# A change to a kernel

A Trainium2 kernel in Tile. Each change is traced through the code before it is run; then its result is given, and at the end why.

## The inputs

From the reference program:

~~~python
D_MODEL = 1024
BATCH = 1
SEQ = 4096
DEPTH = 1
D_G = D_MODEL // 4
N_GROUPS = 5
D_MIX = N_GROUPS * D_G
N_SUB = 4
HEAD_DIM = D_G // N_SUB
CONV_A = 3
CONV_D = 31
CHUNK = 128
POOL_WINDOWS = (2, 4, 8, 16)
MEM_LEN = 256
LN_EPS = 1e-5
DEEPNORM_ALPHA = (2.0 * DEPTH) ** 0.25
DEEPNORM_BETA = (8.0 * DEPTH) ** -0.25
SPLIT_SIZES = (D_G, D_G, D_G, D_G, D_G, D_G, D_G, D_G, D_G, D_MIX)
D_IN = sum(SPLIT_SIZES)
SPLIT_OFFSETS = tuple(int(o) for o in np.cumsum(SPLIT_SIZES)[:-1])
kernel_name = "hybrid_parallel_conv_sgu_pool_conformer_memxattn"
_drawn_inputs = setup_inputs
def setup_inputs(seed: int = 0) -> dict:
    key = jax.random.key(seed)
    ks = jax.random.split(key, 20)
    L = DEPTH
    def nrm(k, shape, scale):
        return jax.random.normal(k, shape, jnp.float32) * scale
    return {
        "x": nrm(ks[0], (BATCH, SEQ, D_MODEL), 1.0),
        "mem": nrm(ks[1], (BATCH, MEM_LEN, D_MODEL), 1.0),
        "w_in": nrm(ks[2], (L, D_MODEL, D_IN), D_MODEL ** -0.5),
        "conv_a_w": nrm(ks[3], (L, CONV_A, D_G), CONV_A ** -0.5),
        "sg_ln_g": 1.0 + nrm(ks[4], (L, D_G), 0.05),
        "sg_ln_b": nrm(ks[5], (L, D_G), 0.05),
        "sg_w": nrm(ks[6], (L, N_SUB, CHUNK, CHUNK), CHUNK ** -0.5),
        "sg_b": 1.0 + nrm(ks[7], (L, N_SUB, CHUNK), 0.1),
        "pool_w": nrm(ks[8], (L, N_SUB, HEAD_DIM, HEAD_DIM), HEAD_DIM ** -0.5),
        "pool_scale": 1.0 + nrm(ks[9], (L, D_G), 0.1),
        "cc_dw_w": nrm(ks[10], (L, CONV_D, D_G), CONV_D ** -0.5),
        "cc_dw_b": nrm(ks[11], (L, D_G), 0.02),
        "cc_ln_g": 1.0 + nrm(ks[12], (L, D_G), 0.05),
        "cc_ln_b": nrm(ks[13], (L, D_G), 0.05),
        "cc_pw_w": nrm(ks[14], (L, D_G, D_G), D_G ** -0.5),
        "w_kv": nrm(ks[15], (L, D_MODEL, 2 * D_G), D_MODEL ** -0.5),
        "w_out": nrm(ks[16], (L, D_MIX, D_MODEL), D_MIX ** -0.5 * DEEPNORM_BETA),
        "ln_g": 1.0 + nrm(ks[17], (L, D_MODEL), 0.05),
        "ln_b": nrm(ks[18], (L, D_MODEL), 0.05),
    }
def setup_inputs(seed=0):
    import zlib
    import numpy as np
    out = dict(_drawn_inputs(seed))
    spreads = {}
    factors = {'mem': 4.291,
     'sg_ln_g': 51.263,
     'sg_ln_b': 44.727,
     'sg_b': 33.235,
     'pool_scale': 22.829,
     'cc_dw_b': 8.0,
     'cc_ln_g': 33.556,
     'cc_ln_b': 30.047,
     'w_kv': 4.183}
    for name, (base, spread) in spreads.items():
        noise = np.random.default_rng([zlib.crc32(name.encode()), seed]).standard_normal(out[name].shape)
        drawn = base * np.exp(spread * noise) if base else spread * noise
        out[name] = __import__('jax').numpy.asarray(drawn.astype(out[name].dtype))
    for name, factor in factors.items():
        out[name] = (out[name] * factor).astype(out[name].dtype)
    return out
~~~

## The kernel

This version passes the check below.

~~~python
import math
from contextlib import ExitStack
import numpy as np
import concourse.bass as bass
import concourse.tile as tile
from concourse import mybir
from concourse.masks import make_identity
from concourse._compat import with_exitstack
F32 = mybir.dt.float32
F32R = mybir.dt.float32r
I32 = mybir.dt.int32
AF = mybir.ActivationFunctionType
ALU = mybir.AluOpType
AX = mybir.AxisListType
P = 128
SEQ = 4096
DM = 1024
NK = DM // P
T = 512
NB = SEQ // T
NC4 = T // P
DG = 256
DMIX = 1280
NKO = DMIX // P
EPS = 1e-5
ALPHA = 2.0 ** 0.25
TAPS = 31
HALO = 30
CH = 16
GC0 = math.sqrt(2.0 / math.pi)
GC1 = 0.044715
M_XA, M_BA, M_CA, M_U, M_V, M_XC, M_DA, M_DG, M_Q = (0, 2, 4, 6, 8, 10, 12, 14, 16)
M_GA, M_GB, M_GC, M_GD, M_GE = (18, 20, 22, 24, 26)
@with_exitstack
def trunk(ctx, tc, a, out):
    nc = tc.nc
    cp = ctx.enter_context(tc.tile_pool(name="cp", bufs=1))
    wp = ctx.enter_context(tc.tile_pool(name="wp", bufs=20))
    xp = ctx.enter_context(tc.tile_pool(name="xp", bufs=11))
    rp = ctx.enter_context(tc.tile_pool(name="rp", bufs=3))
    tp = ctx.enter_context(tc.tile_pool(name="tp", bufs=4))
    sp = ctx.enter_context(tc.tile_pool(name="sp", bufs=4))
    pm = ctx.enter_context(tc.tile_pool(name="pm", bufs=4, space=bass.MemoryType.PSUM))
    pa = ctx.enter_context(tc.tile_pool(name="pa", bufs=4, space=bass.MemoryType.PSUM))
    dp = ctx.enter_context(tc.tile_pool(name="dp", bufs=1, space=bass.MemoryType.DRAM))
    uid = [0]
    def nm(s):
        uid[0] += 1
        return f"{s}_{uid[0]}"
    SLOTS = {"din": 4, "acc": 3, "ln": 4, "gd": 4, "th": 2, "c": 6, "k": 8, "q": 2}
    def tt(tag):
        n = T + 32 if tag in ("din", "c") else T
        return tp.tile([P, n], F32, tag=tag, name=nm(tag), bufs=SLOTS[tag])
    def const(shape, src=None, dt=F32):
        t = cp.tile(shape, dt, name=nm("c"), tag=nm("ct"))
        if src is not None:
            nc.sync.dma_start(out=t, in_=src)
        return t
    def bank(pool, tag):
        return pool.tile([P, T], F32, tag=tag, name=nm(tag))
    def split(src, pool, tag):
        shape = list(src.shape)
        hi = pool.tile(shape, F32R, tag=tag, name=nm("hi"))
        lo = pool.tile(shape, F32R, tag=tag, name=nm("lo"))
        split_to(hi, lo, src)
        return hi, lo
    def split_to(hi, lo, src):
        nc.scalar.copy(out=hi, in_=src)
        nc.vector.tensor_tensor(out=lo, in0=src, in1=hi.bitcast(F32), op=ALU.subtract)
    def rstd_of(dst, var, n, eps):
        x = sp.tile([P, n], F32, tag="nx", name=nm("nx"))
        nc.vector.tensor_scalar(out=x, in0=var, scalar1=float(eps), scalar2=None, op0=ALU.add)
        y = sp.tile([P, n], F32, tag="ny", name=nm("ny"))
        nc.vector.tensor_scalar(out=y.bitcast(I32), in0=x.bitcast(I32), scalar1=-0.5, scalar2=float(0x5F3759DF),
                                op0=ALU.mult, op1=ALU.add)
        for it in range(3):
            s = sp.tile([P, n], F32, tag="na", name=nm("na"))
            nc.vector.tensor_tensor(out=s, in0=y, in1=y, op=ALU.mult)
            b = sp.tile([P, n], F32, tag="nb", name=nm("nb"))
            nc.vector.scalar_tensor_tensor(out=b, in0=s, scalar=-0.5, in1=x, op0=ALU.mult, op1=ALU.mult)
            z = dst if it == 2 else sp.tile([P, n], F32, tag="ny", name=nm("ny"))
            nc.vector.scalar_tensor_tensor(out=z, in0=b, scalar=1.5, in1=y, op0=ALU.add, op1=ALU.mult)
            y = z
    def load_w(m):
        raw = rp.tile([P, NK, P], F32, tag="raw", name=nm("wraw"))
        nc.sync.dma_start(out=raw, in_=a["w_in"][m])
        return split(raw, wp, "w")
    def load_x(b):
        his, los = [], []
        for k in range(0, NK, 2):
            raw = rp.tile([P, 2, T], F32, tag="raw", name=nm("xraw"))
            nc.sync.dma_start(out=raw, in_=a["xT"][:, k:k + 2, b * T:(b + 1) * T])
            hi, lo = split(raw, xp, "x")
            his += [hi[:, 0], hi[:, 1]]
            los += [lo[:, 0], lo[:, 1]]
        return his, los
    def inproj(w, x):
        whi, wlo = w
        xhi, xlo = x
        ps = bank(pm, "mm")
        for k in range(NK):
            nc.tensor.matmul(out=ps, lhsT=whi[:, k], rhs=xlo[k], start=(k == 0), stop=False)
            nc.tensor.matmul(out=ps, lhsT=wlo[:, k], rhs=xhi[k], start=False, stop=False)
            nc.tensor.matmul(out=ps, lhsT=whi[:, k], rhs=xhi[k], start=False, stop=(k == NK - 1))
        return ps
    h = [dp.tile([NKO, P, T], F32, tag=f"h{b}", name=f"h{b}") for b in range(NB)]
    ident = const([P, P])
    make_identity(nc, ident)
    def load_first():
        raw = rp.tile([P, NK, P], F32, tag="raw", name=nm("wraw"))
        w = [wp.tile([P, NK, P], F32R, tag="w", name=nm("w")) for _ in range(2)]
        his, los = [], []
        def half(k4):
            sl = slice(k4, k4 + 4)
            nc.sync.dma_start(out=raw[:, sl], in_=a["w_in"][M_DG, :, sl])
            split_to(w[0][:, sl], w[1][:, sl], raw[:, sl])
        half(0)
        for k in range(NK):
            if k == 4:
                half(4)
            if k % 2 == 0:
                hi, lo = (xp.tile([P, 2, T], F32R, tag="x", name=nm("x")) for _ in range(2))
            xr = tt("k" if k < 6 else "q")
            nc.sync.dma_start(out=xr, in_=a["xT"][:, k, :T])
            his.append(hi[:, k % 2])
            los.append(lo[:, k % 2])
            split_to(his[k], los[k], xr)
        return tuple(w), (his, los)
    PH_DA = [M_DG, M_DA, M_DG + 1, M_DA + 1, M_GD, M_GD + 1, M_XA, M_CA, M_BA, M_GA]
    PH_EB = [M_Q, M_V, M_V + 1, M_Q + 1, M_GE, M_U, M_GE + 1, M_U + 1, M_GB, M_GB + 1]
    PH_AC = [M_XA + 1, M_CA + 1, M_BA + 1, M_GA + 1, M_GC, M_GC + 1]
    def start(phase, early):
        w = {m: load_w(m) for m in phase[:early]}
        x = load_x(0)
        w.update((m, load_w(m)) for m in phase[early:])
        return w, x
    def start_first(phase):
        w0, x = load_first()
        return {phase[0]: w0, **{m: load_w(m) for m in phase[1:]}}, x
    at_start = start_first(PH_DA)
    dww = const([P, 2, TAPS], a["dw_w"])
    caw = const([P, 2, 3], a["conv_a"])
    dwb1 = const([P, 2], a["dw_b"])
    dwb = const([P, 2])
    nc.vector.tensor_scalar(out=dwb, in0=dwb1, scalar1=2.0, scalar2=None, op0=ALU.mult)
    dlg = const([P, 2], a["cc_g"])
    dlb = const([P, 2], a["cc_b"])
    wpw0, wpw1, wpw2 = (tt("k").rearrange("p (k n) -> p k n", k=2) for _ in range(3))
    nc.sync.dma_start(out=wpw0, in_=a["pw"])
    wpw = wpw1.bitcast(F32R), wpw2.bitcast(F32R)
    split_to(*wpw, wpw0)
    cmask = const([P, 2], a["pool_mask"])
    cinv = const([P, 2], a["pool_inv"])
    ccnt = const([P, 2, CH], a["pool_cnt"])
    def pool_weights():
        bd = tt("c")[:, :2 * P].rearrange("p (i c) -> p i c", i=2)
        nc.vector.memset(bd, 0.0)
        for g in range(4):
            i, j = divmod(g, 2)
            nc.sync.dma_start(out=bd[64 * j:64 * j + 64, i, 64 * j:64 * j + 64], in_=a["pool_w"][g])
        sc = tt("c")[:, :DG]
        nc.sync.dma_start(out=sc, in_=a["pool_scale"])
        res = []
        for i in range(2):
            wt = rp.tile([P, NK, P], F32, tag="raw", name=nm("wct"))
            nc.sync.dma_start(out=wt, in_=a["w_cT"][i])
            wf = rp.tile([P, NK, P], F32, tag="raw", name=nm("wcf"))
            for k4 in range(0, NK, 4):
                ps = bank(pa, "ax").rearrange("p (k c) -> p k c", k=4)
                for k in range(4):
                    nc.tensor.matmul(out=ps[:, k], lhsT=wt[:, k4 + k], rhs=bd[:, i], start=True, stop=True)
                nc.vector.tensor_tensor(
                    out=wf[:, k4:k4 + 4], in0=ps,
                    in1=sc[:, None, P * i:P * i + P].broadcast_to([P, 4, P]), op=ALU.mult)
            res.append(split(wf, wp, "w"))
        return res
    halo = {}
    def keep(key, src):
        t = sp.tile([P, src.shape[1]], F32, tag=f"h{key[0]}", name=nm("hl"))
        nc.gpsimd.tensor_copy(out=t, in_=src)
        halo[key] = t
    def begin(b, key, dst):
        if b == 0:
            nc.gpsimd.memset(dst, 0.0)
        else:
            nc.gpsimd.tensor_copy(out=dst, in_=halo[key])
    def d_in(b, i, w, x):
        pg = inproj(w[M_DG + i], x)
        th = tt("th")
        nc.scalar.activation(out=th[:, :T], in_=pg, func=AF.Tanh, scale=0.5)
        pd = inproj(w[M_DA + i], x)
        din = tt("din")
        begin(b, ("d", i), din[:, :HALO])
        nc.vector.scalar_tensor_tensor(out=din[:, HALO:HALO + T], in0=th[:, :T], scalar=1.0, in1=pd,
                                       op0=ALU.add, op1=ALU.mult)
        keep(("d", i), din[:, T:T + HALO])
        return din
    def d_conv(din, i):
        acc = tt("acc")[:, :T]
        nc.scalar.activation(out=acc, in_=din[:, 0:T], func=AF.Identity, bias=dwb[:, i:i + 1],
                             scale=dww[:, i, 0:1])
        for k in range(1, TAPS):
            nc.vector.scalar_tensor_tensor(out=acc, in0=din[:, k:k + T], scalar=dww[:, i, k:k + 1],
                                           in1=acc, op0=ALU.mult, op1=ALU.add)
        return acc
    def gate(ps, tag):
        g = tt(tag)[:, :T]
        nc.scalar.activation(out=g, in_=ps, func=AF.Silu)
        return g
    def pooling(b, i, w, x):
        px = inproj(w[M_XC + i], x)
        xw = tt("c")
        begin(b, ("c", i), xw[:, :CH])
        nc.scalar.copy(out=xw[:, CH:CH + T], in_=px)
        keep(("c", i), xw[:, T:T + CH])
        s = xw
        shifts = (1, 2) if i == 0 else (1, 2, 4, 8)
        need = sum(shifts)
        end = CH + T
        for n, d in enumerate(shifts):
            need -= d
            st = CH - need
            r = tt("c")
            if n == len(shifts) - 1:
                nc.vector.scalar_tensor_tensor(out=r[:, st:end], in0=s[:, st - d:end - d],
                                               scalar=cmask[:, i:i + 1], in1=s[:, st:end],
                                               op0=ALU.mult, op1=ALU.add)
            else:
                nc.vector.tensor_tensor(out=r[:, st:end], in0=s[:, st:end], in1=s[:, st - d:end - d],
                                        op=ALU.add)
            s = r
        y = tt("c")[:, :T]
        nc.vector.scalar_tensor_tensor(out=y, in0=s[:, CH:end], scalar=cinv[:, i:i + 1],
                                       in1=xw[:, CH:end], op0=ALU.mult, op1=ALU.subtract)
        if b == 0:
            q = tt("c")
            nc.vector.tensor_tensor(out=q[:, :CH], in0=s[:, CH:2 * CH], in1=ccnt[:, i], op=ALU.mult)
            nc.vector.tensor_tensor(out=y[:, :CH], in0=q[:, :CH], in1=xw[:, CH:2 * CH], op=ALU.subtract)
        g = gate(inproj(w[M_GC + i], x), "c")
        nc.vector.tensor_tensor(out=y, in0=y, in1=g, op=ALU.mult)
        nc.sync.dma_start(out=h[b][4 + i], in_=y)
    def stats(toks):
        mv = sp.tile([P, NC4, 2], F32, tag="mv", name=nm("mv"))
        for c in range(NC4):
            st = sp.tile([P, 6], F32, tag="st", name=nm("st"))
            nc.vector.bn_stats(out=st, in_=toks[c])
            nc.vector.bn_aggr(out=mv[:, c], in_=st)
        rs = sp.tile([P, NC4], F32, tag="rs", name=nm("rs"))
        rstd_of(rs, mv[:, :, 1], NC4, 4.0 * EPS)
        return mv, rs
    def token_norm(srcs):
        toks = []
        for c2 in range(2):
            ps = bank(pa, "ax").rearrange("p (c n) -> p c n", c=2)
            for c in range(2):
                for i in range(2):
                    nc.tensor.transpose(out=ps[:, c, P * i:P * i + P],
                                        in_=srcs[i][:, (2 * c2 + c) * P:(2 * c2 + c + 1) * P], identity=ident)
                toks.append(ps[:, c])
        mv, rs = stats(toks)
        nb = sp.tile([P, NC4], F32, tag="nmr", name=nm("nmr"))
        nc.vector.scalar_tensor_tensor(out=nb, in0=mv[:, :, 0], scalar=-1.0, in1=rs, op0=ALU.mult, op1=ALU.mult)
        norms = []
        for c in range(NC4):
            if c % 2 == 0:
                n = tt("ln")[:, :T].rearrange("p (c n) -> p c n", c=2)
            nc.scalar.activation(out=n[:, c % 2], in_=toks[c], func=AF.Identity, bias=nb[:, c:c + 1],
                                 scale=rs[:, c:c + 1])
            norms.append(n[:, c % 2])
        return norms
    def d_act(norms):
        zs = []
        for i in range(2):
            ps = bank(pa, "ax")
            for c in range(NC4):
                nc.tensor.transpose(out=ps[:, P * c:P * c + P], in_=norms[c][:, P * i:P * i + P],
                                    identity=ident)
            z = tt("ln")[:, :T]
            nc.scalar.activation(out=z, in_=ps, func=AF.Silu, bias=dlb[:, i:i + 1], scale=dlg[:, i:i + 1])
            zhi, zlo = (tt("c")[:, :T].bitcast(F32R) for _ in range(2))
            nc.scalar.copy(out=zhi, in_=z)
            nc.gpsimd.tensor_tensor(out=zlo, in0=z, in1=zhi.bitcast(F32), op=ALU.subtract)
            zs.append((zhi, zlo))
        return zs
    def d_out(b, zs, gd):
        whi, wlo = wpw
        for i in range(2):
            ps = bank(pa, "ax")
            sl = slice(P * i, P * i + P)
            for k in range(2):
                zhi, zlo = zs[k]
                nc.tensor.matmul(out=ps, lhsT=wlo[:, k, sl], rhs=zhi, start=(k == 0), stop=False)
                nc.tensor.matmul(out=ps, lhsT=whi[:, k, sl], rhs=zhi, start=False, stop=False)
                nc.tensor.matmul(out=ps, lhsT=whi[:, k, sl], rhs=zlo, start=False, stop=(k == 1))
            y = tt("ln")[:, :T]
            nc.vector.tensor_tensor(out=y, in0=ps, in1=gd[i], op=ALU.mult)
            nc.sync.dma_start(out=h[b][6 + i], in_=y)
    sgg = const([P, 2])
    def setup_eb():
        k1, k2 = ([tt("k").rearrange("p (j m) -> p j m", j=2).bitcast(F32R) for _ in range(2)] for _ in range(2))
        vm = tt("k")[:, :T].rearrange("p (i m) -> p i m", i=2)
        wT = tt("k")[:, :T].rearrange("p (h t) -> p h t", h=4)
        sgc = tt("k")[:, :DG].rearrange("p (i t) -> p i t", i=2)
        pk = [bank(pa, "ax") for _ in range(2)]
        pv = [bank(pa, "ax") for _ in range(2)]
        for k in range(NK):
            wk = tt("c")[:, :T]
            nc.sync.dma_start(out=wk, in_=a["w_kv"][k])
            mt = tt("c")[:, :256]
            nc.sync.dma_start(out=mt, in_=a["memT"][k])
            for i in range(2):
                nc.tensor.matmul(out=pk[i][:, :256], lhsT=wk[:, P * i:P * i + P], rhs=mt,
                                 start=(k == 0), stop=(k == NK - 1))
                nc.tensor.matmul(out=pv[i][:, :256], lhsT=mt[:, P * i:P * i + P], rhs=wk[:, 256:512],
                                 start=(k == 0), stop=(k == NK - 1))
        for i in range(2):
            nc.vector.memset(k2[i][64:].bitcast(F32), 0.0)
            for j in range(2):
                src = pk[i][64 * j:64 * j + 64, :256]
                for d in (0, 64):
                    nc.scalar.mul(out=k1[i][d:d + 64, j], in_=src, mul=0.125)
                nc.vector.scalar_tensor_tensor(out=k2[i][:64, j], in0=src, scalar=0.125,
                                               in1=k1[i][:64, j].bitcast(F32), op0=ALU.mult, op1=ALU.subtract)
            nc.scalar.mul(out=vm[:, i], in_=pv[i][:, :256], mul=0.5)
        raw = tt("c")[:, :T].rearrange("p (h t) -> p h t", h=4)
        nc.sync.dma_start(out=raw, in_=a["sg_wT"])
        nc.gpsimd.affine_select(out=wT, in_=raw, pattern=[[0, 4], [1, P]], compare_op=ALU.is_ge, fill=0.0,
                                base=0, channel_multiplier=-1)
        g0 = sp.tile([P, 2], F32, tag="g0", name="g0")
        nc.sync.dma_start(out=g0, in_=a["sg_g"])
        nc.vector.tensor_scalar(out=sgg, in0=g0, scalar1=0.25, scalar2=None, op0=ALU.mult)
        bb = tt("c")[:, :DG]
        nc.sync.dma_start(out=bb, in_=a["sg_b_bc"])
        bs = tt("c")[:, :DG].rearrange("p (i t) -> p i t", i=2)
        nc.sync.dma_start(out=bs, in_=a["sg_bs"])
        ps = bank(pa, "ax")
        for i in range(2):
            for j in range(2):
                g = 2 * i + j
                nc.tensor.matmul(out=ps[64 * j:64 * j + 64, P * i:P * i + P], lhsT=bb[:, 64 * g:64 * g + 64],
                                 rhs=wT[:, g], start=True, stop=True)
        s = tt("c")[:, :DG].rearrange("p (i t) -> p i t", i=2)
        nc.vector.tensor_tensor(out=s, in0=ps[:, :DG].rearrange("p (i t) -> p i t", i=2), in1=bs, op=ALU.add)
        nc.vector.tensor_scalar(out=sgc, in0=s, scalar1=0.25, scalar2=None, op0=ALU.mult)
        return (k1, k2), vm, wT, sgc
    def gelu2(ps):
        sq = tt("th")[:, :T]
        nc.scalar.activation(out=sq, in_=ps, func=AF.Square)
        z = tt("th")[:, :T]
        nc.vector.scalar_tensor_tensor(out=z, in0=sq, scalar=1.0 / GC1, in1=ps, op0=ALU.add, op1=ALU.mult)
        t = tt("th")[:, :T]
        nc.scalar.activation(out=t, in_=z, func=AF.Tanh, scale=GC0 * GC1)
        r = tt("din")[:, :T]
        nc.vector.scalar_tensor_tensor(out=r, in0=t, scalar=1.0, in1=ps, op0=ALU.add, op1=ALU.mult)
        return r
    def silu2(ps):
        t = tt("th")[:, :T]
        nc.scalar.activation(out=t, in_=ps, func=AF.Tanh, scale=0.5)
        r = tt("gd")[:, :T]
        nc.vector.scalar_tensor_tensor(out=r, in0=t, scalar=1.0, in1=ps, op0=ALU.add, op1=ALU.mult)
        return r
    def queries(i, w, x):
        pq = inproj(w[M_Q + i], x)
        qs = []
        for j in range(2):
            q = tt("q").bitcast(F32R)
            src = pq[64 * j:64 * j + 64]
            nc.scalar.copy(out=q[:64], in_=src)
            nc.vector.tensor_tensor(out=q[64:], in0=src, in1=q[:64].bitcast(F32), op=ALU.subtract)
            qs.append(q)
        return qs
    def softmax(i, qs, kk):
        pn = [[None] * NC4 for _ in range(2)]
        for c2 in range(2):
            sc = [bank(pa, "ax").rearrange("p (c m) -> p c m", c=2) for _ in range(2)]
            for c in range(2):
                t0 = (2 * c2 + c) * P
                for j in range(2):
                    for r, k in enumerate(kk):
                        nc.tensor.matmul(out=sc[j][:, c], lhsT=qs[j][:, t0:t0 + P], rhs=k[i][:, j],
                                         start=(r == 0), stop=(r == 1))
            for j in range(2):
                mx = sp.tile([P, 2], F32, tag="mx", name=nm("mx"))
                nc.vector.tensor_reduce(out=mx, in_=sc[j], axis=AX.X, op=ALU.max, negate=True)
                e = tt("c")[:, :T].rearrange("p (c m) -> p c m", c=2)
                su = sp.tile([P, 2], F32, tag="su", name=nm("su"))
                for c in range(2):
                    nc.scalar.activation(out=e[:, c], in_=sc[j][:, c], func=AF.Exp, bias=mx[:, c:c + 1],
                                         accum_out=su[:, c:c + 1])
                ri = sp.tile([P, 2], F32, tag="ri", name=nm("ri"))
                nc.vector.reciprocal(out=ri, in_=su)
                for c in range(2):
                    nc.vector.tensor_scalar(out=e[:, c], in0=e[:, c], scalar1=ri[:, c:c + 1], scalar2=None,
                                            op0=ALU.mult)
                    pn[j][2 * c2 + c] = e[:, c]
        return pn
    def values(b, i, pn, vm, w, x):
        po = bank(pa, "ax")
        for j in range(2):
            for mc in range(2):
                pt = bank(pa, "ax")
                for c in range(NC4):
                    nc.tensor.transpose(out=pt[:, P * c:P * c + P], in_=pn[j][c][:, P * mc:P * mc + P],
                                        identity=ident)
                pT = tt("acc")[:, :T]
                nc.scalar.copy(out=pT, in_=pt)
                g = 2 * i + j
                nc.tensor.matmul(out=po[64 * j:64 * j + 64], lhsT=vm[:, mc, 64 * g:64 * g + 64], rhs=pT,
                                 start=(mc == 0), stop=(mc == 1))
        g = silu2(inproj(w[M_GE + i], x))
        y = tt("ln")[:, :T]
        nc.vector.tensor_tensor(out=y, in0=po, in1=g, op=ALU.mult)
        nc.sync.dma_start(out=h[b][8 + i], in_=y)
    def inproj_tok(w, x, c2):
        xhi, xlo = x
        ps = bank(pm, "mm")
        for c in range(2):
            t0 = (2 * c2 + c) * P
            for k in range(NK):
                whi, wlo = w[M_V + k // 4]
                whi, wlo = (v.rearrange("p (k n) m -> p k (n m)", n=2)[:, k % 4] for v in (whi, wlo))
                for l, r in ((xlo, whi), (xhi, wlo), (xhi, whi)):
                    nc.tensor.matmul(out=ps[:, DG * c:DG * c + DG], lhsT=l[k][:, t0:t0 + P], rhs=r,
                                     start=(k == 0 and l is xlo), stop=(k == NK - 1 and l is xhi and r is whi))
        return ps
    def normed(vs):
        mv, rs = stats(vs)
        for c in range(NC4):
            nc.vector.tensor_scalar(out=vs[c], in0=vs[c], scalar1=mv[:, c, 0:1], scalar2=rs[:, c:c + 1],
                                    op0=ALU.subtract, op1=ALU.mult)
        return vs
    def mixing(b, vn, ug, wT, sgc):
        for i in range(2):
            ps = bank(pa, "ax")
            for c in range(NC4):
                for j in range(2):
                    g = 2 * i + j
                    nc.tensor.matmul(out=ps[64 * j:64 * j + 64, P * c:P * c + P],
                                     lhsT=vn[c][:, 64 * g:64 * g + 64], rhs=wT[:, g], start=True, stop=True)
            y = tt("ln")[:, :T]
            nc.vector.scalar_tensor_tensor(
                out=y.rearrange("p (c t) -> p c t", c=NC4), in0=ps.rearrange("p (c t) -> p c t", c=NC4),
                scalar=sgg[:, i:i + 1], in1=sgc[:, i:i + 1].broadcast_to([P, NC4, P]), op0=ALU.mult, op1=ALU.add)
            nc.vector.tensor_tensor(out=y, in0=y, in1=ug[i], op=ALU.mult)
            nc.sync.dma_start(out=h[b][2 + i], in_=y)
    def phase_eb(w, x, rest, ahead):
        for b in range(NB):
            vs, us = [], []
            def v_of(c2):
                v = gelu2(inproj_tok(w, x, c2))
                vs.extend([v[:, :DG], v[:, DG:]])
            q0 = queries(0, w, x)
            v_of(0)
            if b == 0:
                v_of(1)
                kk, vm, wT, sgc = setup_eb()
            p0 = softmax(0, q0, kk)
            if b:
                v_of(1)
            q1 = queries(1, w, x)
            next(rest, None)
            values(b, 0, p0, vm, w, x)
            vn = normed(vs)
            p1 = softmax(1, q1, kk)
            us = [gelu2(inproj(w[M_U], x))]
            next(rest, None)
            values(b, 1, p1, vm, w, x)
            us.append(gelu2(inproj(w[M_U + 1], x)))
            next(rest, None)
            ug = []
            for i in range(2):
                g = silu2(inproj(w[M_GB + i], x))
                nc.gpsimd.tensor_tensor(out=g, in0=g, in1=us[i], op=ALU.mult)
                ug.append(g)
            if b < NB - 1:
                x = load_x(b + 1)
            else:
                got = ahead()
            mixing(b, vn, ug, wT, sgc)
        return got
    def short_conv(b, i, w, x, between=None):
        xs = tt("c")[:, :T]
        nc.scalar.copy(out=xs, in_=inproj(w[M_XA + i], x))
        pca = inproj(w[M_CA + i], x)
        pr = tt("c")
        begin(b, ("a", i), pr[:, :2])
        nc.vector.tensor_tensor(out=pr[:, 2:2 + T], in0=pca, in1=xs, op=ALU.mult)
        keep(("a", i), pr[:, T:T + 2])
        acc = tt("c")[:, :T]
        nc.scalar.activation(out=acc, in_=pr[:, 0:T], func=AF.Copy, scale=caw[:, i, 0:1])
        for k in (1, 2):
            nc.vector.scalar_tensor_tensor(out=acc, in0=pr[:, k:k + T], scalar=caw[:, i, k:k + 1],
                                           in1=acc, op0=ALU.mult, op1=ALU.add)
        if between:
            between()
        pba = inproj(w[M_BA + i], x)
        y = tt("c")[:, :T]
        nc.vector.tensor_tensor(out=y, in0=pba, in1=acc, op=ALU.mult)
        g = gate(inproj(w[M_GA + i], x), "c")
        nc.vector.tensor_tensor(out=y, in0=y, in1=g, op=ALU.mult)
        nc.sync.dma_start(out=h[b][i], in_=y)
    def phase_da(w, x, ahead):
        tail = None
        for b in range(NB):
            dins = [d_in(b, i, w, x) for i in range(2)]
            if tail is not None:
                norms = token_norm(tail[0])
            gd = [gate(inproj(w[M_GD + i], x), "gd") for i in range(2)]
            zs = []
            short_conv(b, 0, w, x, (lambda: zs.extend(d_act(norms))) if tail else None)
            if tail is not None:
                d_out(b - 1, zs, tail[1])
            if b < NB - 1:
                x = load_x(b + 1)
            else:
                got = ahead()
            tail = ([d_conv(dins[i], i) for i in range(2)], gd)
        def rest():
            norms = token_norm(tail[0])
            yield
            zs = d_act(norms)
            yield
            d_out(NB - 1, zs, tail[1])
            yield
        return *got, rest()
    def phase_ac(w, x, ahead):
        for b in range(NB):
            short_conv(b, 1, w, x)
            for i in range(2):
                pooling(b, i, w, x)
            if b < NB - 1:
                x = load_x(b + 1)
            else:
                got = ahead()
        return got
    def load_out():
        wo = []
        for k in range(NKO):
            raw = rp.tile([P, DM], F32, tag="raw", name=nm("woraw"))
            nc.sync.dma_start(out=raw, in_=a["w_out"][k])
            wo.append(split(raw, wp, "w"))
        return wo
    def load_h(b):
        hh = []
        for k in range(0, NKO, 2):
            raw = rp.tile([P, 2, T], F32, tag="raw", name=nm("hraw"))
            nc.sync.dma_start(out=raw, in_=h[b][k:k + 2].rearrange("k p t -> p k t"))
            if k < 4:
                hi, lo = split(raw, xp, "x")
                hh += [(hi[:, 0], lo[:, 0]), (hi[:, 1], lo[:, 1])]
            else:
                for j in range(2):
                    hi, lo = (tt(("din", "ln", "gd")[k // 2 - 2])[:, :T].bitcast(F32R) for _ in range(2))
                    split_to(hi, lo, raw[:, j])
                    hh.append((hi, lo))
        return hh
    def to_ac():
        w, x = start(PH_AC, 6)
        w[M_XC], w[M_XC + 1] = pool_weights()
        return w, x
    w, x, rest = phase_da(*at_start, lambda: start(PH_EB, 8))
    w, x = phase_eb(w, x, rest, to_ac)
    wo = phase_ac(w, x, load_out)
    lng, lnb = ([tt("k")[:, :T] for _ in range(2)] for _ in range(2))
    for n in range(2):
        nc.sync.dma_start(out=lng[n], in_=a["ln_g"][:, T * n:T * n + T])
        nc.sync.dma_start(out=lnb[n], in_=a["ln_b"][:, T * n:T * n + T])
    hn = load_h(0)
    for b in range(NB):
        hh = hn
        for c in range(NC4):
            r0 = b * T + c * P
            if c == 2 and b < NB - 1:
                hn = load_h(b + 1)
            r = [tt("c")[:, :T] for _ in range(2)]
            for n in range(2):
                nc.sync.dma_start(out=r[n], in_=a["x"][r0:r0 + P, T * n:T * n + T])
            st = sp.tile([P, 2, 6], F32, tag="st2", name=nm("st2"))
            ps = [bank(pm, "mm") for _ in range(2)]
            steps = [(n, k) for k in range(NKO) for n in range(2)]
            if r0 == SEQ - P:
                steps.sort()
            for n, k in steps:
                hi, lo = hh[k]
                whi, wlo = wo[k]
                for l, ww in ((lo, whi), (hi, wlo), (hi, whi)):
                    nc.tensor.matmul(out=ps[n], lhsT=l[:, P * c:P * c + P], rhs=ww[:, T * n:T * n + T],
                                     start=(k == 0 and l is lo), stop=(k == NKO - 1 and ww is whi and l is hi))
            for n in range(2):
                nc.vector.scalar_tensor_tensor(out=r[n], in0=r[n], scalar=ALPHA, in1=ps[n],
                                               op0=ALU.mult, op1=ALU.add)
                nc.vector.bn_stats(out=st[:, n], in_=r[n])
            mv = sp.tile([P, 2], F32, tag="mv2", name=nm("mv2"))
            nc.vector.bn_aggr(out=mv, in_=st)
            rs = sp.tile([P, 1], F32, tag="rs2", name=nm("rs2"))
            rstd_of(rs, mv[:, 1:2], 1, EPS)
            for n in range(2):
                nc.vector.scalar_tensor_tensor(out=r[n], in0=r[n], scalar=mv[:, 0:1], in1=lng[n],
                                               op0=ALU.subtract, op1=ALU.mult)
                nc.vector.scalar_tensor_tensor(out=r[n], in0=r[n], scalar=rs, in1=lnb[n],
                                               op0=ALU.mult, op1=ALU.add)
                nc.sync.dma_start(out=out[r0:r0 + P, T * n:T * n + T], in_=r[n])
def _layout(i):
    c = np.ascontiguousarray
    f = {k: np.asarray(v) for k, v in i.items()}
    def ch(v, n=2):
        return c(v.reshape(n, P).T)
    w_in = f["w_in"][0]
    wt = c(w_in.reshape(NK, P, 28, P).transpose(2, 1, 0, 3))
    wt[M_V:M_V + 2] = w_in[:, M_V * P:M_V * P + DG].reshape(2, 4, P, 2, P).transpose(0, 2, 1, 3, 4).reshape(2, P, NK, P)
    cols = np.arange(P)
    win = np.zeros((2, P), np.int64)
    win[0] = np.where(cols < 64, 2, 4)
    win[1] = np.where(cols < 64, 8, 16)
    t1 = np.arange(1, CH + 1)
    arrays = {
        "x": c(f["x"][0]),
        "xT": c(f["x"][0].T.reshape(NK, P, SEQ).transpose(1, 0, 2)),
        "w_in": wt,
        "w_cT": c(w_in[:, M_XC * P:M_XC * P + DG].T.reshape(2, P, NK, P)),
        "w_out": c(f["w_out"][0].reshape(NKO, P, DM)),
        "w_kv": c(f["w_kv"][0].reshape(NK, P, 512)),
        "memT": c(f["mem"][0].T.reshape(NK, P, 256)),
        "dw_w": c(f["cc_dw_w"][0].T.reshape(2, P, TAPS).transpose(1, 0, 2)),
        "dw_b": ch(f["cc_dw_b"][0]),
        "cc_g": ch(f["cc_ln_g"][0]),
        "cc_b": ch(f["cc_ln_b"][0]),
        "pw": c(f["cc_pw_w"][0].reshape(2, P, DG).transpose(1, 0, 2)),
        "pool_w": c(f["pool_w"][0]),
        "pool_scale": c(np.broadcast_to(f["pool_scale"][0], (P, DG))),
        "pool_mask": c((win > 2 * (1 + 3 * np.arange(2))[:, None]).astype(np.float32).T),
        "pool_inv": c((1.0 / win).astype(np.float32).T),
        "pool_cnt": c((1.0 / np.minimum(t1[None, None, :], win[:, :, None])).astype(np.float32).transpose(1, 0, 2)),
        "sg_wT": c(f["sg_w"][0].transpose(2, 0, 1)),
        "sg_g": ch(f["sg_ln_g"][0]),
        "sg_b_bc": c(np.broadcast_to(f["sg_ln_b"][0], (P, DG))),
        "sg_bs": c(np.repeat(f["sg_b"][0].reshape(2, 2, P).transpose(1, 0, 2), 64, axis=0)),
        "conv_a": c(f["conv_a_w"][0].T.reshape(2, P, 3).transpose(1, 0, 2)),
        "ln_g": c(np.broadcast_to(f["ln_g"][0], (P, DM))),
        "ln_b": c(np.broadcast_to(f["ln_b"][0], (P, DM))),
    }
    return arrays
def kernel(**inputs):
    import concourse.bacc as _bacc
    from concourse.bass_utils import run_bass_kernel_spmd as _run
    nc = _bacc.Bacc("TRN2", target_bir_lowering=False, num_devices=1)
    arrays = {f"in_{k}": v for k, v in _layout(inputs).items()}
    aps = {k[3:]: nc.dram_tensor(k, v.shape, mybir.dt.from_np(v.dtype), kind="ExternalInput").ap()
           for k, v in arrays.items()}
    out = nc.dram_tensor("out", (SEQ, DM), F32, kind="ExternalOutput").ap()
    with tile.TileContext(nc) as tc:
        trunk(tc, aps, out)
    r = _run(nc, [arrays], core_ids=[0])
    return r.results[0]["out"].reshape(1, SEQ, DM)
~~~

## The check

Each version is built for the chip and then run in the instruction-level simulator with its race detector on. The run must end, and the outputs must be finite and agree with the reference within bounds. A version can fail by a data race, a semaphore race, a deadlock, NaN or inf, wrong values, a read of memory that it has not written, or a refusal by the build. The simulator fills memory that was never written with NaN and refuses most reads of bytes that still belong to an earlier tile. Tile gives a tile its slot at its first write; tiles of one tag take their slots in the order in which the code first writes them, while other ready work may be reordered; a deadlock over slots is found when the kernel is built.

## Change 1, to the kernel above

~~~diff
--- before.py
+++ after.py
@@ -47,7 +47,7 @@
     def nm(s):
         uid[0] += 1
         return f"{s}_{uid[0]}"
-    SLOTS = {"din": 4, "acc": 3, "ln": 4, "gd": 4, "th": 2, "c": 6, "k": 8, "q": 2}
+    SLOTS = {"din": 4, "acc": 3, "ln": 4, "gd": 4, "th": 2, "c": 6, "k": 7, "q": 3}
     def tt(tag):
         n = T + 32 if tag in ("din", "c") else T
         return tp.tile([P, n], F32, tag=tag, name=nm(tag), bufs=SLOTS[tag])
~~~

### Trace

1. The diff has one hunk, in `SLOTS`. Tag `k` goes from 8 slots to 7 and tag `q` from 2 to 3. Both allocate `[P, T]` F32, 2048 bytes per partition. No index, shape or instruction changes.

2. Does the space change? One 2048-byte slot leaves `k` and one joins `q`, so the sum for `tp` is the same to the byte. Space closes there.

3. Tag `q` users are `load_first` (`tt("k" if k < 6 else "q")`, two tiles) and `queries`, two tiles per call. A third slot only lets the next call's first tile start earlier. Every `q` tile of `queries` is fully written, `q[:64]` by the scalar copy and `q[64:]` by the subtract, before the score matmuls read it. Nothing breaks here.

4. Tag `k` at the start. `load_first` writes 6 tiles, each dead after its `split_to`. Then `wpw0` is the 7th tile and takes the last slot. `wpw1` and `wpw2` are the 8th and 9th and reuse slots of finished `xr` tiles, whose readers depend on nothing later. `wpw0` dies at `split_to(*wpw, wpw0)`. From here `wpw1` and `wpw2` stay live.

5. How long do they live? `d_out` reads them through `whi, wlo = wpw`. Calls for blocks 0 to 6 are inside `phase_da` at b = 1..7. The last one, `d_out(NB - 1, zs, tail[1])`, is in `rest()` and runs at the third `next(rest, None)` of `phase_eb`, b = 0. That is after `setup_eb()`, `softmax(0, ...)`, `values(0)`, `softmax(1, ...)` and `values(1)` in code order.

6. `setup_eb` at b = 0 wants 7 `k` tiles. First writes in code order: the memset of `k2[0]`, the mul into `k1[0]`, `vm`, `k2[1]`, `k1[1]`, then `wT` by `affine_select`, then `sgc` by the last `tensor_scalar`. All are still read later by softmax, values or mixing.

7. Count before the change: 8 slots less 2 for `wpw1`/`wpw2` leaves 6, filled through `wT`. Only `sgc` waits for the last `d_out`. Its source `s` is already written and holds one of 6 `c` slots. Could that alone stall? `softmax(1)` holds four `c` tiles, and `d_act` gets one slot for its first `zhi`. The other three wait for `values(1)`, which needs none of them. Then `d_out` runs, and `sgc` is first read in `mixing`, after it. This agrees with the passing kernel.

8. Count after the change: 7 less 2 leaves 5, filled by `k2[0]`, `k1[0]`, `vm`, `k2[1]`, `k1[1]`. `wT` now has no slot until a `wpw` tile is released, so `affine_select` waits for the last `d_out`.

9. Can the last `d_out` be reached with `wT` pending? Inside `setup_eb`, `ps = bank(pa, "ax")` is first written by the matmul with `rhs=wT[:, g]`, so that first write waits for `wT`. Tiles of one tag take slots in the order of their first writes in the code. Every later `ax` tile, among them `sc` in softmax, `ps` in `token_norm(tail[0])`, `ps` in `d_act` and `ps` in `d_out`, comes behind this one. The `d_out` matmuls therefore cannot take a bank.

10. The cycle is: `wT` needs a `k` slot; the slot comes from the release of `wpw1` or `wpw2`; that needs the last `d_out`; its `ax` bank stands behind the bias `ps`; that `ps` needs `wT`.

11. Is there another exit? Tag `c` has the same lock: `s` is first written from `ps`, and the `zhi`/`zlo` tiles that `d_out` reads are `c` tiles behind it. No other `k` tile can free a slot: `k1` and `k2` are read by `softmax(1)`, whose `sc` banks are also behind `ps`, and `vm` by `values`. The cycle holds in both tags.

12. Remaining `k` users, `lng` and `lnb`, are four tiles after phase eb, when `wpw` and the eb constants are dead. They would fit in 7 slots.

13. Weighing: space and the `q` tag close, and no unordered access arises because slots are still handed over with their releases. The slot cycle does not depend on timing, only on code order, so the build should meet it while allocating slots. The forecast is a deadlock found at the build.

Verdict before the run: it deadlocks (chance of passing: 4 in 100).

### Result

The version deadlocked.

~~~text
DeadlockException: Deadlock detected!
Tile k_655_4081 (needed by I-4169, InstTensorScalarAffineSelect from kernel.py::327) is waiting for a slot of tag 'k' of pool 'tp' (bufs=7); all of that tag's slots are held by k_62_210, k_63_211, k_650_4076, k_651_4077, k_652_4078, k_653_4079, k_654_4080.
Tile q_704_4273 (needed by I-4274, InstTensorCopy from kernel.py::368) is waiting for a slot of tag 'q' of pool 'tp' (bufs=3); all of that tag's slots are held by q_638_3956, q_639_3959, q_703_4270.
Tile gd_812_4693 (needed by I-4694, InstTensorScalarPtr from kernel.py::360) is waiting for a slot of tag 'gd' of pool 'tp' (bufs=4); all of that tag's slots are held by gd_568_3595, gd_570_3622, gd_737_4389, gd_799_4608.
Tile lo_951_5376 (needed by I-5378, InstTensorTensor from kernel.py::69) is waiting for a slot of tag 'x' of pool 'xp' (bufs=11); all of that tag's slots are held by hi_817_4728, hi_820_4734, hi_823_4740, hi_826_4746, hi_947_5369, hi_950_5375, lo_818_4729, lo_821_4735, lo_824_4741, lo_827_4747, lo_948_5370.
Tile xraw_1076_6008 (needed by I-6009, InstDMACopy from kernel.py::92) is waiting for a slot of tag 'raw' of pool 'rp' (bufs=3); all of that tag's slots are held by xraw_949_5373, xraw_952_5379, xraw_955_5385.
Tile mm_835_4807 (needed by I-4808, InstMatmult from kernel.py::423) is waiting for a slot of tag 'mm' of pool 'pm' (bufs=4); all of that tag's slots are held by mm_702_4245, mm_810_4666, mm_813_4696, mm_832_4776.
If the tiles on a line above must be live at the same time, raise bufs= for their tag or give some of them another tag.
  line 651, in kernel: with tile.TileContext(nc) as tc:
~~~

## Trying a fix

Steps 8 to 10 found this fault: `k_655_4081` is `wT`, stopped at the `affine_select`. Tag `k` has bufs=7, held by `wpw1` and `wpw2` (`k_62_210`, `k_63_211`) and by `k1`, `k2` and `vm` (`k_650_4076` to `k_654_4080`).

~~~diff
--- before.py
+++ after.py
@@ -146,5 +146,5 @@
     dlg = const([P, 2], a["cc_g"])
     dlb = const([P, 2], a["cc_b"])
-    wpw0, wpw1, wpw2 = (tt("k").rearrange("p (k n) -> p k n", k=2) for _ in range(3))
+    wpw0, wpw1, wpw2 = (tt(g).rearrange("p (k n) -> p k n", k=2) for g in ("k", "k", "q"))
     nc.sync.dma_start(out=wpw0, in_=a["pw"])
     wpw = wpw1.bitcast(F32R), wpw2.bitcast(F32R)
~~~

With `wpw2` in `q`, tag `k` holds `wpw1` and five tiles of `setup_eb`, so `wT` takes the seventh slot and only `sgc` waits for the last `d_out`, as in the passing kernel. Until then `q` leaves two slots for `queries`, the old count; afterwards all three serve it. The space is unchanged. The remaining risk is an ordering effect of the third `q` slot in later blocks, which looks small. Chance of passing: 94 in 100.

The patched version passed the check.

The pass bears out the slot count: with `wpw2` in `q`, the build orders every instruction and the values agree; the patched version was not run on a chip. The patch cures the fault for the check. It gives up the third `q` slot for `queries` until the last `d_out` of phase eb's block 0. Allocating `wT` under `q` is another place by the same count, untested, but would hold that slot through phase eb.

## Why change 1 failed

The rule that decides the case is in the check's text: tiles of one tag are first written in the order in which the code writes them. The `ax` banks that `d_out` needs therefore cannot pass the bank that `wT` feeds in `setup_eb`. Before the change an eighth `k` slot protected these lines: `wT` had a slot at once, and only `sgc`, first read in `mixing`, waited for the release.

On a chip. The build stops while the instructions are being ordered, so no program exists and nothing reaches a chip.

The trace in hindsight. The forecast was right. Steps 8 to 10 decided it, and they hold: the tag ran out at the sixth tile that `setup_eb` writes under it, and the holder list leaves no exit through another `k` release. Step 3 also stands: `q_703_4270` took the third `q` slot early and `q_704_4273` waited. The message lists neither `ax` nor `c`, so the ordering in steps 9 and 11 rests on the stated slot rule rather than on a printed line. The patched version fits step 7: with `wT` placed and `sgc` alone waiting, as in the passing kernel, the build completes.

To carry over. When a tag loses a slot, count the tiles still live from the earlier phase plus the new phase's tiles in order of first write. Then check whether a tile left without a slot holds back, by its data or through the write order of any tag, something that the releasing reader needs.
